# A change to a kernel

A Trainium2 kernel in raw Bass. Each change is traced through the code before it is run; then its result is given, and at the end why.

## The inputs

From the reference program:

~~~python
D_MODEL = 1024
BATCH = 1
SEQ = 512
DEPTH = 1
CHUNK = 64
EPS = 1e-6
A_HEADS = 8
A_HEAD_DIM = 64
A_WIDTH = A_HEADS * A_HEAD_DIM
A_LEFT_CHUNKS = 8
A_MAX_REL = 128
B_HEADS = 8
B_KEY_DIM = 64
B_VAL_DIM = 64
B_KWIDTH = B_HEADS * B_KEY_DIM
B_VWIDTH = B_HEADS * B_VAL_DIM
C_HEADS = 8
C_Q_RANK = 256
C_KV_RANK = 128
C_NOPE = 64
C_ROPE = 32
C_V = 64
C_WIDTH = C_HEADS * C_V
C_QBLOCK = 128
ROPE_BASE = 10000.0
N_BRANCH = 3
BRANCH_WIDTH = 512
D_FF = 4 * D_MODEL
IN_SPLIT_SIZES = (A_WIDTH, A_WIDTH, A_WIDTH,
                  B_KWIDTH, B_KWIDTH, B_VWIDTH, B_VWIDTH,
                  C_Q_RANK, C_KV_RANK, C_ROPE,
                  N_BRANCH * D_MODEL)
IN_COLS = sum(IN_SPLIT_SIZES)
DEPTH_2 = 2
Q_BLOCK = 128
N_MIXERS = 2
SB_HEADS = 16
SB_HEAD_DIM = D_MODEL // SB_HEADS
DIFF_HEADS = 8
DIFF_HEAD_DIM = D_MODEL // (2 * DIFF_HEADS)
DIFF_V_DIM = 2 * DIFF_HEAD_DIM
ROPE_THETA = 500000.0
ROT_DIM = DIFF_HEAD_DIM // 4
D_FF_2 = -(-8 * D_MODEL // (3 * 256)) * 256
def setup_inputs(seed=0):
    out = dict(first_inputs(seed))
    for name, value in second_inputs(seed + 1).items():
        if name != "x":
            out[name + "_2"] = value
    return out
def setup_inputs(seed=0):
    import zlib
    import numpy as np
    out = dict(_drawn_inputs(seed))
    spreads = {}
    factors = {'rel_bias': 3.809,
     'mla_q_norm_g': 8.0,
     'mla_kv_norm_g': 7.627,
     'attn_norm_2': 3.023,
     'q_norm_2': 8.0,
     'k_norm_2': 8.0,
     'lambda_q1_2': 4.648,
     'lambda_k1_2': 3.596,
     'lambda_q2_2': 3.644,
     'lambda_k2_2': 8.0,
     'sub_norm_2': 28.834,
     'ffn_norm_2': 3.21}
    for name, (base, spread) in spreads.items():
        noise = np.random.default_rng([zlib.crc32(name.encode()), seed]).standard_normal(out[name].shape)
        drawn = base * np.exp(spread * noise) if base else spread * noise
        out[name] = __import__('jax').numpy.asarray(drawn.astype(out[name].dtype))
    for name, factor in factors.items():
        out[name] = (out[name] * factor).astype(out[name].dtype)
    return out
~~~

## The kernel

This version passes the check below. Parts that the changes do not touch are left out, as marked.

~~~python
from contextlib import ExitStack
import numpy as np
import concourse.bass as bass
from concourse import mybir
ALU = mybir.AluOpType
ACT = mybir.ActivationFunctionType
F32 = mybir.dt.float32
F32R = mybir.dt.float32r
U32 = mybir.dt.uint32
I32 = mybir.dt.int32
AX = mybir.AxisListType.X
P = 128
# ... lines 13 to 28 left out
def const_array():
# ... lines 30 to 33 left out
    def put(n, v):
        c[:, CX[n]:CX[n] + v.shape[1]] = v
    put("ident", a == b)
    put("onesD", np.full((P, P), 1.0 / D))
    put("bd64", same / 64.0)
    put("ones128", np.full((P, P), 1.0 / 128))
    for lv in range(1, 7):
# ... lines 41 to 43 left out
        put(f"M{lv}", pairs.reshape(P, -1, 2, half)[:, :, 1, :].reshape(P, 32))
    put("M0", a % 64 == b[:, 0:64])
    put("AQ", -1.0 * (same & (a <= b)))
    put("AK", -1.0 * (same & (a > b)))
# ... lines 48 to 102 left out
                products, rest = t
                yield products, []
                if not ahead:
                    yield [], rest
                    rest = []
        owed += ratio
        while s and (owed >= 1 or not m):
            owed -= 1
            t = next(side, None)
            s = t is not None
            if s:
                yield t, rest
                rest = []
        yield [], rest
class Unit:
    def __init__(self, kind, w, k0, nk, c0, ncol, src, ev, **arg):
        self.kind, self.w, self.k0, self.nk, self.c0, self.ncol = kind, w, k0, nk, c0, ncol
        self.src, self.ev, self.arg = src, ev, arg
        self.n = ncol // P if kind == "rows" else 4
        self.chunks, self.banks = [], []
        self.done, self.act, self.dve, self.scaled = ([0] * self.n for _ in range(4))
        self.sig = self.tile = 0
    def keys(self):
        name, idx = self.w
        if self.kind == "rows":
            return [(name, idx, self.k0, self.nk, self.c0, self.ncol)]
        return [(name, idx, 2 * i, 2, self.c0, self.ncol) for i in range(4)]
    def end(self):
        return self.done[-1]
    def halved(self, j):
        return self.arg.get("halves") and j == self.n - 1
    def half_bank(self, j, half):
        return (self.banks[j], 4)[half]
def rows(w, k0, nk, c0, ncol, src, ev, **arg):
    return Unit("rows", w, k0, nk, c0, ncol, src, ev, **arg)
def cols(w, c0, ncol, src, ev, **arg):
    return Unit("cols", w, 0, 8, c0, ncol, src, ev, **arg)
PRODUCTS = (("A12", "B21"), ("A11", "B11"), ("A22", "T4"), ("S1", "T1"), ("S2", "T2"), ("S4", "B22"), ("S3", "T3"))
WEIGHT_PART = {n: i for i, n in enumerate(("A11", "A12", "A22", "A21", "S1", "S2", "S4", "S3"))}
TOKEN_SUMS = ("T1", "T2", "T3", "T4")
TOKEN_PARTS = {"B21": (4, 0), "B11": (0, 0), "B22": (4, 1)}
TOKEN_ORDER = ("B21", "B11", "B22")
class Seven:
    kind = "win"
    def __init__(self, w, c0, norm, stage, ev, **arg):
        self.w, self.c0, self.norm, self.stage, self.ev, self.arg = w, c0, norm, stage, ev, arg
        self.v = self.group = 0
        self.at = {}
    def product(self, k):
        return self.at[k]
    def banks(self):
        return ((4, 5), (6, 7))[self.v % 2]
    def tiles(self, role=0):
        i = (3 * self.group + role if self.ev != "relu2" else self.group) % 4
        return 2 * i, 2 * i + 1
class Attn:
    def __init__(self, name, heads, item0, X, TB, P1, PT):
        self.name, self.nt, self.item0 = name, 4 * heads, item0
        self.X, self.TB, self.P1, self.PT = X, TB, P1, PT
        self.e, self.w, self.t, self.o = 1, 2, 4, 5
    def i(self, i):
        return self.item0 + i + 1
    def pair(self, p):
        return self.item0 // 8 + p + 1
    def where(self, i):
        return i // 8, i % 8 // 2, i % 2
    def to(self, i):
        return self.PT[i // 8 % len(self.PT)][i % 2]
    def ends(self, n):
        return n // 8 if n % 8 == 7 and 0 <= n < self.nt else None
ATTN = {
    "A": Attn("A", 8, 0, (4, 5, 0, 1), (6,), (0, 1, 2, 3), (("F7", "F5"), ("F8", "F1"))),
    "C0": Attn("C0", 4, 32, (4, 5, 0), (6, 1), (4, 5, 6, 7), (("F7", "F2"),)),
    "C1": Attn("C1", 4, 48, (4, 5, 0), (6, 1), (4, 5, 6, 7), (("F7", "F2"),)),
}
class Diff:
    def __init__(self, g):
        self.g, self.P2, self.P1 = g, ((0, 1, 2), (0, 1, 2, 3))[g], ((3, 4), (4, 5))[g]
        self.PT = (("F8",) * 4, ("F8", "F0") * 2)[g]
    def X(self, i):
        return 0 if self.g and i and i % 2 == 0 else 4
    def late(self, i):
        return self.g == 0 or i == 1
    def ms(self, h):
        return 5 if self.g == 0 and h == 3 else 6
    def i(self, i):
        return 16 * self.g + i + 1
    def h(self, h):
        return 4 * self.g + h + 1
    def since(self, n, k):
        for h in range(4):
            if n == 4 * h + 7 + k + (h < 3):
                return h
DIFF = (Diff(0), Diff(1))
C_BANKS = (5, 0, 4)
C_HEADS = (("F1", "F3"), ("F4", "F0"))
SB_X, SB_T, SB_O = (4, 6), (6, 4), (0, 1)
GAIN_OF = ("mix", "ffn", "both", "ffn0", "attn1", "ffn1")
H_OF_NORM = (0, 2, 3, 4, 5, 6)
NORM_OF_H = {e: v for v, e in enumerate(H_OF_NORM)}
# ... lines 203 to 206 left out
class Plan:
# ... lines 208 to 226 left out
    def low(self):
# ... lines 228 to 239 left out
    def place(self, u):
        while len(u.banks) < u.n:
            u.banks.append(self.banks[self.turn % len(self.banks)])
            self.turn += 1
    def lead(self, units, a, b):
        for u in units:
            self.place(u)
            for j in range(u.n):
                rest = self.due()
                if b == u.nk:
                    first = self.split(units[0].chunks[0] + 2)
                    rest = first + self.ready(u, j) + (self.low() if j else []) + rest
                else:
                    rest = self.low() + rest
# ... lines 254 to 279 left out
    def dense(self, units, more=None, crossed=False, hold=0):
# ... lines 281 to 294 left out
        for u, piece in order:
            tick, extra = self.low() + self.due(), (more or {}).get(n, [])
# ... lines 297 to 300 left out
            self.place(u)
# ... lines 302 to 316 left out
            if u.kind == "cols" and piece[2] == 8:
                if piece[0] == 3:
                    tick.append(("ev", u))
                    if u.ev == "dq":
                        self.heads(u)
                tick += self.split(u.chunks[piece[0]] + 2)
            yield [("mm", u, *piece)], tick
        rest = self.due(True)
        if rest:
            yield [], rest
    def seven(self, u, k):
        first, i = [], u.product(k)
        if k in (2, 5):
            first.append(("wc", u, {2: 1, 5: 2}[k]))
        if k == 5:
            self.defer(1, "wc", u, 3)
        if k in (1, 4):
            first.append(("wcp", u, {1: 1, 4: 2}[k]))
        if i + 3 < 7 * (u.last + 1):
            first.append(("wo_hi", i + 3))
        if i + 2 < 7 * (u.last + 1):
            first.append(("wo_lo", i + 2))
        if k == 6 and u.v + 2 <= u.last:
            first += [("wq", self.wins[u.v + 2]), ("ws", self.wins[u.v + 2])]
        if k == 6:
            self.defer(1, "wc", u, 4)
            if u.ev == "gate":
                self.defer(1, "wsig", u, 0)
                self.defer(2, "wsig", u, 1)
                self.defer(3, "wf", u, 0)
                self.defer(4, "wf", u, 1)
            else:
                for t in range(2):
                    self.defer(1 + t, "wf", u, t)
                    self.defer(1 + t, "wf_hi", u, t)
                    self.defer(2 + t, "wf_lo", u, t)
        return first
    def preparation(self, v, stage, wins, tick):
        more, w = {}, wins[0].v
        last_up = self.last_up[stage]
        def put(n, *step):
            more.setdefault(n, []).append(step)
        put(tick + 3, "wq", wins[0])
        for m in range(8):
            put((13, 14, 15, 17, 18, 19, 21, 22)[m], "hn", v, stage, m)
        put(14, "ws", wins[0])
# ... lines 363 to 378 stand in the diff
        return more
    def run(self, ticks):
        for t in ticks:
            for part in t:
                self.steps.extend(part)
    def attn(self, a):
        for n in range(a.nt + a.o + 2):
            yield [("at", a, n)]
    def diff(self, d):
        for n in range(23):
            yield ([("df_soft", d, n - 1)] if d.g and 1 <= n < 17 else []) + [("df", d, n)]
            h = d.since(n, 1)
            if h is not None:
                yield [("df_norm", d, h)]
            if d.g == 0 and n < 16:
                yield [("df_soft", d, n)]
    def sb(self, g):
        for s in range(15):
            yield [("sb", g, s)]
    def hgrn(self):
        for _ in range(2):
            yield []
        for p in range(4):
            yield [("h_turn", p)]
        for tt in range(4):
            yield [("h_decay", tt)] + {2: [("h_sum", 0)], 3: [("h_part", 0, 1)]}.get(tt, [])
        exps = [(p, lv) for p in range(4) for lv in (1, 2, 3, 7, 4, 5, 6)]
        ends = []
        yield [("h_zero",), ("h_part", 0, 2), ("h_exp", *exps.pop(0))]
        yield [("h_weigh", 0, 1), ("h_part", 0, 3), ("h_exp", *exps.pop(0))]
        weigh = [(0, 2)]
        for p in range(4):
            for lv in range(8):
                tick = [("h_weigh", *w) for w in weigh]
                weigh = []
                part = {1: (p, 4), 2: (p, 5), 3: (p, 6), 4: (p + 1, 1), 5: (p + 1, 2), 7: (p + 1, 3)}.get(lv)
                if part is not None and part[0] < 4:
                    tick.append(("h_part", *part))
                if lv == 3 and p < 3:
                    tick.append(("h_sum", p + 1))
                if ends:
                    tick.append(ends.pop(0))
                if lv < 7:
                    tick.append(("h_score", p, lv))
                    if lv == 2:
                        tick.append(("h_state", p))
# ... lines 425 to 450 left out
        yield [("c_rope",)]
        yield from steps(0)
        second, a = steps(1), ATTN["C0"]
        for i, tick in enumerate(self.attn(a)):
            yield tick + (second.pop(0) if i >= a.nt else [])
        yield from second
        yield from self.attn(ATTN["C1"])
    @property
    def gates(self):
        return [u for u in self.wins if u.ev == "gate"]
    def gate_up(self, n, y):
        out = []
        for m in range(0, 8, 2):
            gates = [rows(("w_in", 0), 0, 8, 4000 + n * 1024 + (m + j) * P, P, ("h", 0), "gate", at=n * 8 + m + j)
                     for j in range(2)]
            up = rows(("w_branch", n), 0, 4, m * P, 256, (y, 0), "up", n=n, m=m, gates=gates)
            self.ups += [(up, 0), (up, 1)]
            out += gates + [up]
        return out
    def out(self, w, k0, nk, src, norm=None, **arg):
        ncol = 1024 // nk
        return [rows(w, k0, nk, c0, ncol, src, "out", m=c0 // P, norm=norm, **arg) for c0 in range(0, D, ncol)]
    def make(self):
        win, win2a, win2b = ("w_in", 0), ("w_in_2", 0), ("w_in_2", 1)
        h0, h1 = ("h", 0), ("merged", 1)
        uA = [rows(win, 0, 8, j * P, P, h0, "qcopy", to="F0", j=j) for j in range(4)]
        uA += [rows(win, 0, 8, 512 + j * P, P, h0, "kcopy", to="F2", j=j) for j in range(4)]
        uA += [cols(win, 1024, 512, h0, "vcopy", to="F3")]
        uB = [rows(win, 0, 8, 1536 + j * P, P, h0, "bq", j=j, wk=4 + j) for j in range(4)]
        uB += [rows(win, 0, 8, 3072 + j * P, P, h0, "bg", j=j, wk=4 + j) for j in range(4)]
        uF = [cols(win, 2048, 512, h0, "bf"), cols(win, 2560, 512, h0, "vcopy", to="F0")]
        uGA = self.gate_up(0, "yA")
        uC = [cols(win, 3584, 416, h0, "c")]
        uGB = self.gate_up(1, "yB")
        uGC = self.gate_up(2, "yC")
        uO = self.out(("w_out", 0), 0, 8, h1, norm=1, add=True)
        ff1, ff2a, ff2b = [], [], []
        tile, self.f_tile = 0, []
        self.wins, self.last_up, self.sequence = [], [], []
        for c in range(8):
            self.f_tile.append(tile)
            up = [rows(("w_ff1", 0), 0, 8, c * 512 + j * P, P, ("h", 2), "relu2", f=c, j=j, tile=tile + j) for j in range(4)]
            if c > 1:
                up = [Seven(("w_ff1", 0), c * 512 + j * P, 1, 0, "relu2", f=c, j=j, tile=tile + j) for j in (0, 2)]
            ff1.append((up, self.out(("w_ff2", 0), 4 * c, 4, ("f", c), norm=2 if c == 7 else None)))
            tile += 4
        for idx, ff, e, norm in ((0, ff2a, 4, 4), (1, ff2b, 6, None)):
# ... lines 498 to 509 stand in the diff
                ff.append((up, self.out(("w_down_2", idx), k0, nj, ("f", f), norm=norm if c == 5 else None,
                                        ship=idx == 1 and c == 5)))
                tile += nj
        ff2b[5][1][-1].arg["halves"] = True
        uq, uk, uv, ud = [], [], [], []
        for g in range(2):
            f = ("F0", "F2", "F3") if g == 0 else ("F4", "F6", "F8")
            uq.append([rows(win2a, 0, 8, g * 512 + j * P, P, ("h", 3), "qcopy", to=f[0], j=j) for j in range(4)])
            uk.append([rows(win2a, 0, 8, 1024 + g * 512 + j * P, P, ("h", 3), "kcopy", to=f[1], j=j) for j in range(4)])
            uv.append([cols(win2a, 2048 + g * 512, 512, ("h", 3), "vcopy", to=f[2])])
            q, k, v = ("F1", "F3", "F4") if g == 0 else ("F6", "F2", "F7")
            ud.append([cols(win2b, g * 512, 512, ("h", 5), "dq", raw="F0", to=q, at=2 * g),
                       cols(win2b, 1024 + g * 512, 512, ("h", 5), "dq", raw="F5", to=k, at=2 * g + 1),
                       cols(win2b, 2048 + g * 512, 512, ("h", 5), "vcopy", to=v)])
        uoS = [self.out(("w_out_2", 0), 4 * g, 4, (f"yS{g}", 0), norm=3 if g else None) for g in range(2)]
        uoD = [self.out(("w_out_2", 1), 4 * g, 4, (f"yD{g}", 0), norm=5 if g else None) for g in range(2)]
        self.uA, self.uB, self.uF, self.uGA, self.uC, self.uGB, self.uGC, self.uO = uA, uB, uF, uGA, uC, uGB, uGC, uO
        self.ff1, self.ff2a, self.ff2b, self.uq, self.uk, self.uv, self.ud = ff1, ff2a, ff2b, uq, uk, uv, ud
        self.uoS, self.uoD = uoS, uoD
        def chain(ff):
            out = list(ff[0][0])
            out += [u for u in ff[1][0] if u.kind == "rows"] + ff[0][1] + [u for u in ff[1][0] if u.kind == "win"]
            for c in range(2, len(ff)):
                n = len(ff[c][0]) // 2
                out += ff[c][0][:n] + ff[c - 1][1][:2] + ff[c][0][n:] + ff[c - 1][1][2:]
            return out + ff[-1][1]
        for stage, ff in enumerate((ff1, ff2a, ff2b)):
            own = [u for u in chain(ff) if u.kind == "win"]
            for n, u in enumerate(own):
                u.v, u.group = len(self.wins), n if stage == 0 else n // 2
                self.wins.append(u)
            for u in own:
                u.last, u.others = own[-1].v, own
            for u, after in zip(chain(ff), chain(ff)[1:]):
                if u.kind == "win":
                    self.sequence += [(u, k) for k in range(7) if k not in u.at]
                    for n, (x, k) in enumerate(self.sequence):
                        x.at[k] = n
                    if after.kind == "win":
                        self.sequence[-1:] = [(after, 0), (u, 6)]
                        after.at[0], u.at[6] = len(self.sequence) - 2, len(self.sequence) - 1
            self.last_up.append([u for up, _ in ff for u in up if u.kind == "rows"][-1])
            turn = 0
            for _, outs in ff:
                for u in outs:
                    while len(u.banks) < u.n:
# ... lines 556 to 604 left out
        def gated(v, stage, tick=7):
            more = roots(v, tick=tick)
            for n, steps in self.preparation(v, stage, [u for u in self.wins if u.stage == stage], tick).items():
# ... lines 608 to 713 left out
SEMS = """pos gain con con2 x0 x1 x2 x3 bias xr0 xr1 xr2 xr3 cw out raw0 raw1
# ... lines 715 to 725 left out
    hn t_s t_hi t_lo b_hi b_lo wq0 wq1 w_s wo_hi wo_lo w_mm w_cp w_c w_sig w_f""".split()
class Once:
    def __init__(self, e, S):
        self.e, self.S, self.seen = e, S, {}
# ... lines 730 to 733 left out
class Memory:
    def __init__(self, nc, ctx):
# ... lines 736 to 738 left out
        self.hh, self.hl = sb("hh", 8 * T, F32R), sb("hl", 8 * T, F32R)
# ... lines 740 to 758 left out
        self.ps = ctx.enter_context(nc.psum_tensor("ps", [P, 8 * T], F32))
# ... lines 760 to 817 left out
    def operand(self, i):
        s = i % 4
        if s < 2:
            return [self.wx[:, 1024 * n + 512 * s:1024 * n + 512 * s + 512].rearrange("p (k c) -> p k c", k=4) for n in range(2)]
        cs = slice(256 + 128 * (s - 2), 384 + 128 * (s - 2))
        return [b[:].rearrange("p (k t) -> p k t", k=8)[:, 0:4, cs] for b in (self.hh, self.hl)]
    def weight_part(self, v, name):
        n = WEIGHT_PART[name]
        return self.Q[v % 2][:, 512 * n:512 * n + 512]
# ... lines 827 to 833 left out
    def tokens(self, name):
        if name in TOKEN_PARTS:
            return [self.token_part(b[:], name) for b in (self.hh, self.hl)]
        return [self.token_sum(b, TOKEN_SUMS.index(name)) for b in (self.sums_high, self.sums_low)]
# ... lines 838 to 933 left out
def tensor_program(pe, S, B, plan):
# ... lines 935 to 950 left out
    def mm_rows(u, a, b):
        j, hi, lo = a // u.nk, *B.chunk(u, 0)
# ... lines 953 to 959 left out
        for k in ks:
            at.wait_ge(*src_ready(plan, u.src, k)[0])
            pe.matmul(out, hi[:, k, cs], B.tile(u.src, k)[0], start=k == 0, stop=False)
        at.wait_ge(*(("w_open_lo", u.chunks[0] + 1) if opened else ("w_lo", u.chunks[0] + 1)))
        for k in ks:
            pe.matmul(out, lo[:, k, cs], B.tile(u.src, k)[0], start=False, stop=False)
        for k in ks:
            at.wait_ge(*src_ready(plan, u.src, k)[1])
            last = pe.matmul(out, hi[:, k, cs], B.tile(u.src, k)[1], start=False, stop=k == u.nk - 1)
# ... lines 969 to 971 left out
    def mm_cols(u, i, a, b):
        hi, lo = B.chunk(u, i)
        at.wait_ge("w_hi", u.chunks[i] + 1)
        at.wait_ge("w_lo", u.chunks[i] + 1)
        for n in range(a, b):
            kk, tt = n // 4, n % 4
            k = 2 * i + kk
            if k == 0:
                empty(u.banks[tt])
            out = B.bank[u.banks[tt]][:, 0:u.ncol]
            high, low = src_ready(plan, u.src, k)
            ts = slice(k * T + tt * P, k * T + tt * P + P)
            at.wait_ge(*high)
            pe.matmul(out, B.hh[:, ts], hi[:, kk, :], start=k == 0, stop=False)
            pe.matmul(out, B.hh[:, ts], lo[:, kk, :], start=False, stop=False)
            at.wait_ge(*low)
            last = pe.matmul(out, B.hl[:, ts], hi[:, kk, :], start=False, stop=k == 7)
            if k == 7:
                last.then_inc(S["mm"], 1)
                emptied[u.banks[tt]] = plan.freed(u, tt)
        if b == 8 and i < 3:
            last.then_inc(S["mm"], 1)
    def mm_half(u, a, b):
        j, half, hi, lo = a // u.nk, a % u.nk // 2, *B.chunk(u, 0)
        at.wait_ge("w_hi", u.chunks[0] + 1)
        at.wait_ge("w_lo", u.chunks[0] + 1)
        cs, ts = slice(j * P, (j + 1) * P), slice(256 * half, 256 * half + 256)
        empty(u.half_bank(j, half))
        out = B.bank[u.half_bank(j, half)][:, ts]
        for k in range(u.nk):
            high, low = src_ready(plan, u.src, k)
            at.wait_ge(*high)
            at.wait_ge(*low)
            pe.matmul(out, hi[:, k, cs], B.tile(u.src, k)[0][:, ts], start=k == 0, stop=False)
            pe.matmul(out, lo[:, k, cs], B.tile(u.src, k)[0][:, ts], start=False, stop=False)
            last = pe.matmul(out, hi[:, k, cs], B.tile(u.src, k)[1][:, ts], start=False, stop=k == u.nk - 1)
        last.then_inc(S["mm"], 1)
    def seven(u, k):
        i, (p, q), half = u.product(k), u.banks(), u.v % 2
        if k == 0:
            empty(q)
        elif k == 1:
            empty(p)
        elif k == 2:
            at.wait_ge("w_cp", 2 * u.v + 1)
        elif k == 4:
            at.wait_ge("w_c", 4 * u.v + 1)
        elif k == 5:
            empty(3)
        elif k == 6:
            at.wait_ge("w_c", 4 * u.v + 2)
        first, second = slice(0, 256), slice(256, 512)
        out = {0: B.bank[q][:, first], 2: B.bank[q][:, first], 3: B.bank[q][:, second],
               5: B.bank[3][:, second if half else first]}.get(k, B.bank[p][:, first])
        (hi, lo), (high, low), name = B.operand(i), B.tokens(PRODUCTS[k][1]), PRODUCTS[k][1]
        ready = TOKEN_ORDER.index(name) + 1 + 3 * u.stage if name in TOKEN_ORDER else TOKEN_SUMS.index(name) + 1 + 4 * u.stage
        at.wait_ge("wo_hi", i + 1)
        at.wait_ge("b_hi" if name in TOKEN_ORDER else "t_hi", ready)
        for n in range(4):
            pe.matmul(out, hi[:, n, :], high[:, n, :], start=n == 0 and k not in (4, 6), stop=False, skip_group_check=True)
        at.wait_ge("b_lo" if name in TOKEN_ORDER else "t_lo", ready)
        for n in range(4):
            pe.matmul(out, hi[:, n, :], low[:, n, :], start=False, stop=False, skip_group_check=True)
        at.wait_ge("wo_lo", i + 1)
        for n in range(4):
            last = pe.matmul(out, lo[:, n, :], high[:, n, :], start=False, stop=n == 3, skip_group_check=True)
        last.then_inc(S["w_mm"], 1)
        if k == 5:
            emptied[3] = (("w_c", 4 * u.v + 3),)
        elif k == 6:
            emptied[p], emptied[q] = (("w_c", 4 * u.v + 4),), (("w_cp", 2 * u.v + 2),)
    def mm(u, i, a, b):
        if u.kind == "rows" and u.halved(a // u.nk):
            mm_half(u, a, b)
        elif u.kind == "rows":
            mm_rows(u, a, b)
        else:
            mm_cols(u, i, a, b)
    def stat(v):
        bank, ones = empty(7), B.const("onesD")
        at.wait_ge("con", 16)
        at.wait_ge("n_add", 7 * v + 7)
        pe.matmul(bank[:], ones, B.W[0][:], start=True, stop=True).then_inc(S["n_st"], 1)
        emptied[7] = (("n_r", 2 * v + 1),)
        if v == 2:
            bank = empty(6)
            at.wait_ge("fin_add", 7)
            pe.matmul(bank[:], ones, B.fin(0), start=True, stop=True).then_inc(S["fin_st"], 1)
            emptied[6] = (("fin_t", 1),)
    def column(v):
        bank = empty(6)
        at.wait_ge(*root_ready(H_OF_NORM[v]))
        for tt in range(4):
            last = pe.matmul(bank[:, tt:tt + 1], B.W[8][:, tt * P:(tt + 1) * P], ident[:, 0:1], start=True, stop=True)
        last.then_inc(S["n_ct"], 1)
        emptied[6] = (("n_c", COLUMN_OF[v] + 1),)
    def attn_scores(a, i):
        p, qt, hf = a.where(i)
        nk, qs = (qt + 1) * P, slice(qt * P, (qt + 1) * P)
        b = a.X[i % len(a.X)]
        bank = empty(b)
        if a.name == "A":
            for name, n in plan.freed(plan.uA[p], 0) + plan.freed(plan.uA[4 + p], 0):
                at.wait_ge(name, n)
            rr = slice(64 * hf, 64 * hf + 64)
# ... lines 1077 to 1350 left out
def scalar_program(act, S, B, plan, load_table, gains):
# ... lines 1352 to 1365 left out
    def split(n):
# ... lines 1367 to 1370 left out
        act.copy(B.wh[s][:, 0:nk * ncol], B.raw[s][:, 0:nk * ncol]).then_inc(S["w_hi"], 1)
    def open_part(n, i):
        cs = open_columns(i)
        at.wait_ge(f"raw{n}", 16)
        act.copy(B.wh[n][:, cs], B.raw[n][:, cs]).then_inc(S["w_hi" if i else "w_open"], 1)
# ... lines 1376 to 1402 left out
    def merge(m):
        if m >= 4:
            at.wait_ge("mm", plan.uGC[-1].end())
        at.wait_ge("x_add", 8 + m + 1)
        act.copy(B.tile(("merged", 1), m)[0], B.xt(m)).then_inc(S["h_hi"], 1)
    def ev(u, *js):
        if u.ev in ("bq", "bg", "gate", "fgate"):
            return sigmoid(u)
        for j in js or range(u.n):
# ... lines 1412 to 1421 left out
            elif u.ev == "relu2":
                n = u.arg["tile"]
                at.wait_ge("ev_d", u.dve[j])
                if n >= 4:
                    at.wait_ge("f_hi", n - 3)
                    at.wait_ge("f_lo", n - 3)
                act.activation(B.W[4 + n % 4][:], B.W[n % 4][:], ACT.Square).then_inc(S["ev_a"], 1)
                at.wait_ge("ev_a", u.act[j])
                high(u, 4 + n % 4)
            elif u.ev == "fup":
                at.wait_ge("ev_d", u.dve[0])
                high(u, u.arg["wk"])
            elif u.ev == "out" and u.arg["norm"] is not None:
                at.wait_ge("ev_d", u.dve[j])
                normed_high(u.arg["norm"], u.arg["m"] + j)
    def ev_low(u, j):
        squares(u.arg["norm"], u.arg["m"] + j)
    def high(u, w):
        js = slice(u.arg["j"] * T, (u.arg["j"] + 1) * T)
        act.copy(B.pair(("f", u.arg["f"]))[0][:, js], B.W[w][:]).then_inc(S["f_hi"], 1)
    def sigmoid(u):
        bank = B.bank[u.banks[0]]
        if u.ev == "gate":
            w = B.W[u.arg["at"] % 4]
            bank = w
        else:
            w = B.W[u.arg["wk"]]
            if "before" in u.arg:
                at.wait_ge("ev_d", u.arg["before"].dve[0])
                if u.ev == "fgate":
                    at.wait_ge("f_lo", u.arg["before"].arg["tile"] + 1)
        at.wait_ge("ev_s", u.scaled[0])
        act.activation(w[:], bank[:], ACT.Exp, scale=-1.0).then_inc(S["ev_a"], 1)
        if u.ev == "fgate":
            sig2(u)
            sig3(u)
    def sig_tile(u):
        return B.W[u.arg["at"] % 4 if u.ev == "gate" else u.arg["wk"]]
    def sig2(u):
        at.wait_ge("ev_a", u.act[0])
        act.activation(sig_tile(u)[:], sig_tile(u)[:], ACT.Ln, bias=one).then_inc(S["sig"], 1)
    def sig3(u):
        at.wait_ge("sig", u.sig - 1)
        act.activation(sig_tile(u)[:], sig_tile(u)[:], ACT.Exp, scale=-1.0).then_inc(S["sig"], 1)
    def weight_high(i):
        u, k = plan.sequence[i]
        name = PRODUCTS[k][0]
        if i >= 4:
            at.wait_ge("w_mm", i - 3)
        if name[0] == "A":
            at.wait_ge(f"wq{u.v % 2}", 16 * (u.v // 2 + 1))
        else:
            at.wait_ge("w_s", 4 * u.v + WEIGHT_PART[name] - 3)
        if i == 7 * u.others[0].v + 2:
            at.wait_ge("mm", plan.last_up[u.stage].end())
        act.copy(B.operand(i)[0], B.weight_part(u.v, name).rearrange("p (k c) -> p k c", k=4)).then_inc(S["wo_hi"], 1)
    def token_high(stage, k):
        at.wait_ge("t_s", 4 * stage + k + 1)
        act.copy(B.token_sum(B.sums_high, k), B.token_sum(B.sums, k)).then_inc(S["t_hi"], 1)
    def part_high(stage, i, last_up):
        at.wait_ge("hn", 8 * stage + 8)
        at.wait_ge("mm", last_up.end())
        act.copy(B.token_part(B.hh[:], TOKEN_ORDER[i]), B.token_part(B.Q[1][:], TOKEN_ORDER[i])).then_inc(S["b_hi"], 1)
    def seven_sigmoid(u, t):
        to, n = B.W[u.tiles(1)[t]], 3 * (2 * plan.gates.index(u) + t)
        if u.group:
            at.wait_ge("w_f", 2 * (u.v - 2) + 2)
        else:
            at.wait_ge("f_hi", u.others[1].arg["tile"])
            at.wait_ge("f_lo", u.others[1].arg["tile"])
        at.wait_ge("w_c", 4 * u.v + 3 + t)
        act.activation(to[:], B.W[u.tiles()[t]][:], ACT.Exp, scale=-1.0).then_inc(S["w_sig"], 1)
        at.wait_ge("w_sig", n + 1)
        act.activation(to[:], to[:], ACT.Ln, bias=one).then_inc(S["w_sig"], 1)
        at.wait_ge("w_sig", n + 2)
        act.activation(to[:], to[:], ACT.Exp, scale=-1.0).then_inc(S["w_sig"], 1)
    def seven_copy(u, n):
        q = B.bank[u.banks()[1]]
        a, b = (B.W[i] for i in u.tiles(2 if u.ev == "up" else 0))
        if n == 1:
            if u.ev == "up" and u.group:
                at.wait_ge("w_f", 2 * (u.v - 2) + 2)
            else:
                tiles, back = [x.arg["tile"] for x in u.others if "tile" in x.arg], u.group - (4 if u.ev == "relu2" else 2)
                free = tiles[back] + 2 if back >= 0 else tiles[0]
                at.wait_ge("f_hi", free)
                at.wait_ge("f_lo", free)
            at.wait_ge("w_mm", u.product(0) + 1)
            act.copy(a[:, 0:256], q[:, 0:256]).then_inc(S["w_cp"], 1)
        else:
            at.wait_ge("w_mm", u.product(3) + 1)
            act.copy(b[:], q).then_inc(S["w_cp"], 1)
    def seven_high(u, t):
        j = u.arg["j"] + t
        at.wait_ge("w_f", 2 * u.v + t + 1)
        act.copy(B.pair(("f", u.arg["f"]))[0][:, j * T:(j + 1) * T],
                 B.W[u.tiles(2 if u.ev == "up" else 0)[t]][:]).then_inc(S["f_hi"], 1)
    def bf(u, i):
        k = B.f4("F1")
        if i < 2:
            for n in (2 * i, 2 * i + 1):
                at.wait_ge("bf_m", n + 1)
                act.activation(B.W[4 + n][:], B.W[4 + n][:], ACT.Exp, scale=-1.0).then_inc(S["bf_e"], 1)
                at.wait_ge("bf_e", 2 * n + 1)
                act.activation(B.W[4 + n][:], B.W[4 + n][:], ACT.Ln, bias=one).then_inc(S["bf_e"], 1)
        else:
# ... lines 1528 to 1530 left out
    def attn(a, n):
# ... lines 1532 to 1545 left out
        if p is not None:
# ... lines 1547 to 1549 left out
            act.copy(B.R[0][:, ys], B.bank[7][:]).then_inc(S["at_yh"], 1)
    def turned(a, i):
# ... lines 1552 to 1556 left out
        act.copy(dst, src).then_inc(S["at_p"], 1)
    def diff(d, n):
        h = d.since(n, 3)
        if h is not None:
            at.wait_ge("df_y", d.h(h))
            act.copy(B.R[2 * d.g][:, h * T:(h + 1) * T], B.W[7 + h % 2][:]).then_inc(S["df_yh"], 1)
# ... lines 1563 to 1577 left out
    def diff_copy(d, i):
# ... lines 1579 to 1586 left out
        act.copy(B.f4(d.PT[h])[:, 0:qt + 1, qt * P:(qt + 1) * P], src).then_inc(S["df_p"], 1)
# ... lines 1588 to 1596 left out
    def h_sum(p):
# ... lines 1598 to 1603 left out
        act.copy(B.h_sums(p), B.bank[6][:]).then_inc(S["hg_cp"], 1)
# ... lines 1605 to 1622 left out
        act.activation(B.h_parts(), B.h_squares(), ACT.Ln, bias=eps, scale=1.0).then_inc(S["hg_r"], 1)
        at.wait_ge("hg_r", 2 * p + 1)
        act.activation(w, w, ACT.Exp, scale=-0.5).then_inc(S["hg_r"], 1)
    def h_low(p):
        at.wait_ge("hg_d", 2 * p + 2)
        to = B.R[2][:, p * T:(p + 1) * T].rearrange("p (t c j) -> p t c j", c=2, j=64)
        act.copy(to, B.h_tokens()).then_inc(S["yb_h"], 1)
# ... lines 1630 to 1648 left out
    def c_heads(g, h, n, name):
        if h % 2:
# ... lines 1651 to 1654 left out
            act.copy(B.F[name][0:96, h * T:(h + 1) * T], B.bank[(6, 1)[h % 2]][0:96, :]).then_inc(S["c_kta"], 1)
    def c_qt(g, h):
        c_heads(g, h, 0, C_HEADS[g][0])
    def c_kv(g, tt):
# ... lines 1659 to 1663 left out
        act.copy(B.c_heads("F2", tt)[:, :, 0:64], src[:, :, 0:64]).then_inc(S["c_ka"], 1)
    def c_kt(g, h):
        c_heads(g, h, 1, C_HEADS[g][1])
    def sb(g, s):
        if g == 0 and s == 0:
            load_table(SIGMOID)
        if 2 <= s < 14:
# ... lines 1671 to 1674 left out
            act.copy(B.sb_turned(v)[:, :, 0:n], B.two_banks(SB_T[g])[:, :, 0:n]).then_inc(S["sb_p"], 1)
        if 3 <= s and s % 3 == 2:
            v, p, _ = sb_item(g, s - 3)
            at.wait_ge("sb_o", v + 1)
            act.copy(B.R[2 * g][:, p * T:(p + 1) * T], B.bank[SB_O[p % 2]][:]).then_inc(S["sb_yh"], 1)
# ... lines 1680 to 1708 left out
    todo = {"begin": begin, "late": late, "split": split, "open": open_part, "first": first, "sq": sq, "root": root, "root2": root2, "merge": merge, "at": attn, "df": diff, "df_soft": diff_soft, "df_norm": diff_norm,
# ... lines 1710 to 1712 left out
            "wo_hi": weight_high, "t_hi": token_high, "b_hi": part_high, "wsig": seven_sigmoid, "wcp": seven_copy, "wf_hi": seven_high}
# ... lines 1714 to 1716 left out
def vector_program(dve, S, B, plan):
    at = Once(dve, S)
    x_done = {}
    def low(lo, src, hi, name):
        dve.tensor_tensor(lo, src, hi.bitcast(F32), ALU.subtract).then_inc(S[name], 1)
# ... lines 1722 to 1775 left out
    def split_low(n):
# ... lines 1777 to 1780 left out
        low(B.wl[s][:, 0:nk * ncol], B.raw[s][:, 0:nk * ncol], B.wh[s][:, 0:nk * ncol], "w_lo")
# ... lines 1782 to 1785 left out
    def open_part(n, i):
        cs = open_columns(i)
        at.wait_ge(*(("w_hi", n + 1) if i else ("w_open", n + 1)))
        low(B.wl[n][:, cs], B.raw[n][:, cs], B.wh[n][:, cs], "w_lo" if i else "w_open_lo")
# ... lines 1790 to 1817 left out
    def merge(m):
        hi, lo = B.tile(("merged", 1), m)
        at.wait_ge("h_hi", 8 + m + 1)
        low(lo, B.xt(m), hi, "h_lo")
# ... lines 1822 to 1851 left out
            elif u.ev == "c" and j % 2 == 0:
                at.wait_ge("n_c", 1)
                at.wait_ge("mm", u.done[j])
                dve.tensor_scalar(B.F["F4"][:, j * 416:(j + 1) * 416], bank[:, 0:416], B.column(0)[:, j:j + 1], None,
                                  ALU.mult).then_inc(S["ev_d"], 1)
            elif u.ev == "gate":
                n = u.arg["at"]
                if n >= 4:
                    before, i = plan.ups[n - 4]
                    at.wait_ge("ev_d", before.dve[i])
                    if before.arg["n"]:
                        at.wait_ge("x_add", plan.x_added[before.arg["n"], before.arg["m"] + i])
                scale(u, j, B.W[n % 4])
            elif u.ev == "relu2":
                n = u.arg["tile"]
                if n >= 4:
                    at.wait_ge("ev_a", plan.tile_unit[n - 4].act[0])
                at.wait_ge(*root_ready(u.src[1]))
                at.wait_ge("mm", u.done[j])
                dve.scalar_tensor_tensor(out=B.W[n % 4][:], in0=bank[:], scalar=0.0, in1=B.W[8][:], op0=ALU.max,
                                         op1=ALU.mult).then_inc(S["ev_d"], 1)
                tile_low(u, B.W[4 + n % 4])
            elif u.ev == "fgate":
                scale(u, j, bank)
            elif u.ev == "fup":
                w = B.W[u.arg["wk"]]
                scale(u, j, bank)
                at.wait_ge("ev_d", u.arg["gate"].dve[0])
                at.wait_ge("ev_s", u.scaled[j])
                dve.tensor_tensor(w[:], bank[:], w[:], ALU.mult).then_inc(S["ev_d"], 1)
                tile_low(u, w)
            elif u.ev == "up":
                ev_up(u, j, bank)
            elif u.ev == "out":
                ev_out(u, j, bank)
    def ev3(u):
        bank, w = B.bank[u.banks[0]], B.W[u.arg["wk"]]
        at.wait_ge("ev_s", u.scaled[0])
        at.wait_ge("sig", u.sig)
        dve.tensor_tensor(w[:], bank[:], w[:], ALU.mult).then_inc(S["ev_d"], 1)
    def ev_low(u, j):
        normed_low(u.arg["norm"], u.arg["m"] + j)
    def tile_low(u, w):
        hi, lo = B.pair(("f", u.arg["f"]))
        js = slice(u.arg["j"] * T, (u.arg["j"] + 1) * T)
        at.wait_ge("f_hi", u.arg["tile"] + 1)
        low(lo[:, js], w[:], hi[:, js], "f_lo")
    def weight_low(i):
        u, k = plan.sequence[i]
        name = PRODUCTS[k][0]
        hi, lo = B.operand(i)
        at.wait_ge("wo_hi", i + 1)
        low(lo, B.weight_part(u.v, name).rearrange("p (k c) -> p k c", k=4), hi, "wo_lo")
    def normed(v, stage, m):
        at.wait_ge("n_r", 2 * v + 2)
        at.wait_ge("h_hi", 8 * H_OF_NORM[v] + m + 1)
        dve.scalar_tensor_tensor(out=B.normed()[:, m, :], in0=B.xt(m), scalar=B.gain_of(v, m), in1=B.W[8][:],
                                 op0=ALU.mult, op1=ALU.mult).then_inc(S["hn"], 1)
    def token_sums(stage, k):
        hn, out = B.normed(), B.token_sum(B.sums, k)
        first, second = slice(0, 256), slice(256, 512)
        at.wait_ge("hn", 8 * stage + (8 if k else 4))
        a, b = {0: (hn[:, 0:4, second], hn[:, 0:4, first]), 1: (hn[:, 4:8, second], B.token_sum(B.sums, 0)),
                2: (hn[:, 4:8, second], hn[:, 0:4, second]), 3: (hn[:, 4:8, first], B.token_sum(B.sums, 1))}[k]
        if k % 2:
            at.wait_ge("t_s", 4 * stage + k)
        dve.tensor_tensor(out, a, b, ALU.subtract).then_inc(S["t_s"], 1)
    def token_low(stage, k):
        at.wait_ge("t_s", 4 * stage + 4)
        at.wait_ge("t_hi", 4 * stage + k + 1)
        low(B.token_sum(B.sums_low, k), B.token_sum(B.sums, k), B.token_sum(B.sums_high, k), "t_lo")
    def part_low(stage, i):
        at.wait_ge("b_hi", 3 * stage + i + 1)
        hi, lo = B.tokens(TOKEN_ORDER[i])
        low(lo, B.token_part(B.Q[1][:], TOKEN_ORDER[i]), hi, "b_lo")
    def combine(u, n):
        p = B.bank[u.banks()[0]]
        r, v = B.bank[3][:, 256:512] if u.v % 2 else B.bank[3][:, 0:256], u.v
        a, b = (B.W[i] for i in u.tiles(2 if u.ev == "up" else 0))
        if n == 1:
            at.wait_ge("w_cp", 2 * v + 1)
            at.wait_ge("w_mm", u.product(1) + 1)
            dve.tensor_tensor(a[:, 0:256], p[:, 0:256], a[:, 0:256], ALU.add).then_inc(S["w_c"], 1)
        elif n == 2:
            at.wait_ge("w_cp", 2 * v + 2)
            at.wait_ge("w_mm", u.product(4) + 1)
            dve.tensor_tensor(a[:, 256:512], p[:, 0:256], b[:, 256:512], ALU.add).then_inc(S["w_c"], 1)
        elif n == 3:
            at.wait_ge("w_mm", u.product(5) + 1)
            at.wait_ge("w_c", 4 * v + 2)
            dve.tensor_tensor(a[:, 256:512], r, a[:, 256:512], ALU.add).then_inc(S["w_c"], 1)
        else:
            at.wait_ge("w_mm", u.product(6) + 1)
            halves = b[:].rearrange("p (h t) -> p h t", h=2)
            dve.tensor_tensor(halves, p[:, 0:256].unsqueeze(1).to_broadcast([P, 2, 256]), halves, ALU.add).then_inc(S["w_c"], 1)
    def seven_value(u, t):
        at.wait_ge("w_c", 4 * u.v + 3 + t)
        if u.ev == "relu2":
            w = B.W[u.tiles()[t]]
            dve.scalar_tensor_tensor(out=w[:], in0=w[:], scalar=0.0, in1=w[:], op0=ALU.max, op1=ALU.mult).then_inc(S["w_f"], 1)
        elif u.ev == "gate":
# ... lines 1953 to 1959 left out
    def seven_low(u, t):
        (hi, lo), j = B.pair(("f", u.arg["f"])), u.arg["j"] + t
        js = slice(j * T, (j + 1) * T)
        at.wait_ge("f_hi", u.arg["tile"] + t + 1)
        low(lo[:, js], B.W[u.tiles(2 if u.ev == "up" else 0)[t]][:], hi[:, js], "f_lo")
# ... lines 1965 to 2020 left out
    def attn(a, n):
# ... lines 2022 to 2028 left out
        if p is not None:
# ... lines 2030 to 2032 left out
            low(B.R[1][:, ys], B.bank[7][:], B.R[0][:, ys], "at_yl")
# ... lines 2034 to 2058 left out
    def diff(d, n):
# ... lines 2060 to 2068 left out
        if h is not None:
            hs = slice(h * T, (h + 1) * T)
            at.wait_ge("df_yh", d.h(h))
            low(B.R[2 * d.g + 1][:, hs], B.W[7 + h % 2][:], B.R[2 * d.g][:, hs], "df_yl")
# ... lines 2073 to 2155 left out
    def h_low(p):
        ps = slice(p * T, (p + 1) * T)
        at.wait_ge("yb_h", p + 1)
        to, high = (B.R[i][:, ps].rearrange("p (t c j) -> p t c j", c=2, j=64) for i in (3, 2))
        low(to, B.h_tokens(), high, "yb_l")
# ... lines 2161 to 2184 left out
    def sb(g, s):
# ... lines 2186 to 2197 left out
        if 3 <= s and s % 3 == 2:
# ... lines 2199 to 2201 left out
            low(B.R[2 * g + 1][:, ys], B.bank[SB_O[p % 2]][:], B.R[2 * g][:, ys], "sb_yl")
# ... lines 2203 to 2214 left out
    todo = {"late": late, "late2": late2, "split_low": split_low, "open": open_part, "first": first, "add": add, "root": root, "root2": root2, "xfin": xfin, "column": column,
            "merge": merge, "ev": ev, "ev_low": ev_low, "ev_half": ev_half, "ev2": ev2, "ev3": ev3, "bf": bf, "at": attn, "df": diff, "df_soft": diff_soft, "h_turn": h_turn, "h_decay": h_decay, "h_part": h_part, "h_weigh": h_weigh, "h_state": h_state, "h_query": h_query,
            "h_score": h_score, "h_fin": h_fin, "h_low": h_low, "c_norm": c_norm, "c_turn": c_turn, "c_qt": c_qt, "c_kv": c_kv,
            "c_kt": c_kt, "sb": sb, "dn_sum": dn_sum, "dn_mul": dn_mul, "wo_lo": weight_low, "hn": normed, "t_sum": token_sums, "t_lo": token_low,
            "b_lo": part_low, "wc": combine, "wf": seven_value, "wf_lo": seven_low}
# ... lines 2220 to 2222 left out
def gpsimd_program(pool, S, B, plan):
# ... lines 2224 to 2255 left out
    def weight_sums(u):
        at.wait_ge(f"wq{u.v % 2}", 16 * (u.v // 2 + 1))
        for out, a, b, op in (("S1", "A21", "A22", ALU.add), ("S2", "S1", "A11", ALU.subtract),
                              ("S4", "A12", "S2", ALU.subtract), ("S3", "A11", "A21", ALU.subtract)):
            alone()
            pool.tensor_tensor(B.weight_part(u.v, out), B.weight_part(u.v, a), B.weight_part(u.v, b), op).then_inc(S["w_s"], 1)
# ... lines 2262 to 2388 left out
def sync_program(sp, S, B, plan, dram):
# ... lines 2390 to 2442 left out
    def seven(u):
        if u.v - u.others[0].v >= 2:
            at.wait_ge("wo_lo", plan.wins[u.v - 2].product(6) + 1)
        elif u.v % 2:
            at.wait_ge("t_s", 4 * u.stage + 4)
            at.wait_ge("b_lo", 3 * u.stage + 3)
# ... lines 2449 to 2459 left out
    S = {n: ctx.enter_context(nc.semaphore(n)) for n in SEMS}
    B = Memory(nc, ctx)
# ... lines 2462 to 2521 left out
~~~

## The check

Each version is built for the chip and then run in the instruction-level simulator with its race detector on. The run must end, and the outputs must be finite and agree with the reference within bounds. A version can fail by a data race, a semaphore race, a deadlock, NaN or inf, wrong values, a read of memory that it has not written, or a refusal by the build. The simulator fills memory that was never written with NaN and refuses most reads of bytes that still belong to an earlier tile.

## Change 1, to the kernel above

~~~diff
--- before.py
+++ after.py
@@ -363,16 +363,16 @@
         for k in range(4):
             put((21, 24, 26, 28)[k], "t_sum", stage, k)
             put((25, 26, 28, 30)[k], "t_hi", stage, k)
-        end = 32 if stage == 0 else 48
+        end = 32
         for k in range(4):
-            put((29, 33, 34, 35)[k] if stage == 0 else (30, 33, 37, 41)[k], "t_lo", stage, k)
+            put((29, 31, 36, 38)[k], "t_lo", stage, k)
         put(29, "wo_hi", 7 * w)
         put(31, "wo_lo", 7 * w)
         put(30, "wo_hi", 7 * w + 1)
         put(end - 1, "wo_lo", 7 * w + 1)
         for i in range(3):
             put(end + i, "b_hi", stage, i, last_up)
-            put(end + 1 + i + (3 if stage == 0 else 0), "b_lo", stage, i)
+            put(end + 1 + i, "b_lo", stage, i)
         put(end + 4, "wq", wins[1])
         put(end + 4, "ws", wins[1])
         put(end + 3, "wo_hi", 7 * w + 2)
@@ -498,12 +498,12 @@
             for c in range(6):
                 up, k0, nj, f = [], max(4 * c - 2, 0), 4 if c else 2, 8 + 6 * idx + c
                 self.f_tile.append(tile)
-                for j in range(nj if c < 2 else 0):
+                for j in range(2 if c == 1 else nj if c == 0 else 0):
                     c0, wk = (k0 + j) * P, (k0 + j) % 8
                     gate = rows(("w_gate_2", idx), 0, 8, c0, P, ("h", e), "fgate", wk=wk)
                     up += [gate, rows(("w_up_2", idx), 0, 8, c0, P, ("h", e), "fup", gate=gate, wk=wk, f=f, j=j,
                                       tile=tile + j)]
-                for j in ((), (), (0, 2))[min(c, 2)]:
+                for j in ((), (2,), (0, 2))[min(c, 2)]:
                     c0 = (k0 + j) * P
                     gate = Seven(("w_gate_2", idx), c0, e - 1, 1 + idx, "gate")
                     up += [gate, Seven(("w_up_2", idx), c0, e - 1, 1 + idx, "up", gate=gate, f=f, j=j, tile=tile + j)]
~~~

### Trace

1. The hunks in order.
 - `end` becomes 32 for every stage; it places `b_hi`, `b_lo`, `wq`, `ws`, `wo_hi` and `wo_lo`.
 - `t_lo` moves to ticks 29, 31, 36, 38.
 - `b_lo` moves to `end + 1 + i`.
 - Chunk c = 1 of the two gated stages gets rows units for j = 0, 1 only.
 - The same chunk gains one `Seven` gate/up pair at j = 2. This touches the numbering `u.v`, Q[v%2], the operand slots, W tiles, banks 3 to 7, and the `w_*`, `wo_*` and `f_*` semaphores.

2. Is `end` = 32 the right count? Stage 0 has 8 rows units before its first outs and used 32, four ticks a unit. The gated stages had 6 pairs, 12 units, 48 ticks. Now there are 4 pairs, 8 units, 32 ticks, so `end` falls just after `last_up` again. `part_high` also holds `at.wait_ge("mm", last_up.end())`, so its writes to hh are ordered whatever the tick.

3. Can the moved `t_lo` and `b_lo` deadlock? On Vector, `t_sum` is at 21, 24, 26, 28 and `t_lo` at 29 to 38. Its `t_s` wait for 4 is met by the step at 28. `t_hi` at 25 to 30 on Scalar waits only for `t_s`. `b_lo` at 33, 34, 35 waits for `b_hi` at 32, 33, 34, which waits for `hn` and the matmuls. No edge runs backwards. Q[1] is reloaded by `seven` on Sync only after `t_s` is 4·stage+4 and `b_lo` is 3·stage+3, which covers its readers.

4. The W tiles of the new group. With c = 1 the rows use wk = 2, 3; group 0 uses W0 to W5. `seven_copy` and `seven_sigmoid` wait for `f_hi` and `f_lo` at the group's first tile, in stage-local terms 4, so all four rows tiles are finished. Group 1's gate takes W6, W7 and then W0, W1; the sigmoid waits `w_f` for `2 * (u.v - 2) + 2`, after group 0's gate value.

5. The chain now runs gate, up, gate, up without outs between, so an up is followed by a gate. The swap `self.sequence[-1:] = [(after, 0), (u, 6)]` handles any two neighbours, and their banks alternate (4, 5) and (6, 7). `empty(q)` and `empty(p)` wait for the unit two earlier, set in its k == 6 branch. Nothing here forms a visible cycle.

6. The numbering. Stage 0 has chunks 2 to 7 with two units each: 12, v = 0..11. Stage 1 had 4 chunks of 4, 16 units, so stage 2 began at v = 28. Stage 1 now has 2 + 16 = 18, v = 12..29, and stage 2 begins at v = 30. Parity stays even, so Q[0] still comes first and Q[1] still holds the normed tokens.

7. Does the operand slot stay aligned as well? `operand(i)` uses `s = i % 4`: slots 0 and 1 lie in `wx`, slots 2 and 3 in hh and hl, k 0 to 3, columns 256 to 511. The first i of a stage is 7·w. Stage 0: 0, slot 0. Stage 1: 84, slot 0. Stage 2 before the change: 196, slot 0. After it: 210, and 210 % 4 = 2. So operands 210 and 211 go to hh and hl, and 212 to `wx`.

8. What orders that write against hh's readers? `weight_high` guards only `if i == 7 * u.others[0].v + 2`, here i = 212, which now lands in `wx`. For i = 210 it waits `w_mm` 207, a product of stage 1, and `wq0` for the weights. Neither concerns the stage's rows matmuls.

9. The steps are `put(29, "wo_hi", 7 * w)` and `put(30, "wo_hi", 7 * w + 1)`, while rows units run to tick 31. `last_up` reads `B.tile(u.src, k)`, all eight k over 512 tokens, so hh k 0..3 columns 256..511 too. Scalar's `act.copy` to hh and Vector's `wo_lo` write to hl at 31 both precede the `last_up` wait in `b_hi` at 32. The Trainium skill's overview says engines run in parallel and synchronize only through semaphores.

10. Earlier evictions on Scalar at ticks up to 29 wait for earlier units' results, not for the `mm` of the up unit issued in ticks 28 to 31. Its reads stay unordered with the overwrite.

11. Forecast: stage 1 should run through. In stage 2 the first two weight operands overwrite live activations in hh and hl with no semaphore between them and the reading matmuls. The race detector should name this; wrong values would follow from the same bytes.

Verdict before the run: it fails with a data race (chance of passing: 4 in 100).

### Result

The version failed with a data race.

~~~text
RaceCondition: Single-core race (core 0)
WRITE(hh) without proper synchronization with prior op READ(hh) which is PE instruction #9443, but this WRITE is only synchronized with PE instructions through #9440.
Prior Instruction I-11623 :  PE Matmult wait:S[w_lo]>=218 out=[dt.float32@ps_set+512:[[4096, 128], [1, 512]]] in=[dt.float32r@hh_set:[[4096, 128], [1, 512]], dt.float32r@wl1_set:[[1024, 128], [1, 128]]] start_tensor_calc=False stop_tensor_calc=False tile_size=(128, 128) tile_position=(0, 0) 
Current Instruction I-22277 : ACT TensorCopy wait:S[wq0]>=256 out=[dt.float32r@hh_set+256:[[4096, 128], [512, 4], [1, 128]]] in=[dt.float32@Q0_set+512:[[4096, 128], [1, 512]]]  update:S[wo_hi]++1
~~~

## Trying a fix

Steps 7 to 10 found this fault. `wq0>=256` is 16 * (30 // 2 + 1), so v = 30, i = 210; `Q0_set+512` is A12, `hh_set+256` slot 2. PE #9443 is a rows matmul that reads hh. A repair must start each stage in slot 0, with the ring wait adjusted at the boundary; `last_up` waits at ticks 29 and 30 could block Scalar.

~~~diff
--- before.py
+++ after.py
@@ -1024,5 +1024,5 @@
         out = {0: B.bank[q][:, first], 2: B.bank[q][:, first], 3: B.bank[q][:, second],
                5: B.bank[3][:, second if half else first]}.get(k, B.bank[p][:, first])
-        (hi, lo), (high, low), name = B.operand(i), B.tokens(PRODUCTS[k][1]), PRODUCTS[k][1]
+        (hi, lo), (high, low), name = B.operand(i - 7 * u.others[0].v), B.tokens(PRODUCTS[k][1]), PRODUCTS[k][1]
         ready = TOKEN_ORDER.index(name) + 1 + 3 * u.stage if name in TOKEN_ORDER else TOKEN_SUMS.index(name) + 1 + 4 * u.stage
         at.wait_ge("wo_hi", i + 1)
@@ -1468,5 +1468,5 @@
         name = PRODUCTS[k][0]
         if i >= 4:
-            at.wait_ge("w_mm", i - 3)
+            at.wait_ge("w_mm", max(i - 3, 7 * u.others[0].v))
         if name[0] == "A":
             at.wait_ge(f"wq{u.v % 2}", 16 * (u.v // 2 + 1))
@@ -1475,5 +1475,5 @@
         if i == 7 * u.others[0].v + 2:
             at.wait_ge("mm", plan.last_up[u.stage].end())
-        act.copy(B.operand(i)[0], B.weight_part(u.v, name).rearrange("p (k c) -> p k c", k=4)).then_inc(S["wo_hi"], 1)
+        act.copy(B.operand(i - 7 * u.others[0].v)[0], B.weight_part(u.v, name).rearrange("p (k c) -> p k c", k=4)).then_inc(S["wo_hi"], 1)
     def token_high(stage, k):
         at.wait_ge("t_s", 4 * stage + k + 1)
@@ -1900,5 +1900,5 @@
         u, k = plan.sequence[i]
         name = PRODUCTS[k][0]
-        hi, lo = B.operand(i)
+        hi, lo = B.operand(i - 7 * u.others[0].v)
         at.wait_ge("wo_hi", i + 1)
         low(lo, B.weight_part(u.v, name).rearrange("p (k c) -> p k c", k=4), hi, "wo_lo")
~~~

Operands 210 and 211 now go to `wx`; 212 is the first in hh, where the `last_up` guard stands. All three users of `operand` shift alike. Slot 0 was last used by product 208, so `w_mm` 210 orders its reuse; every counted product belongs to the earlier stage, so no cycle arises. The remaining risk is a left-out line that assumes the last operands of stage 1 lie in hh, or a later fault in stage 2. Chance of passing: 85 in 100.

The patched version passed the check.

The run bears out the restart of the slots at each stage; the patched version was not run on a chip. The patch cures the fault and keeps the change. "A repair must start each stage in slot 0" is too strong: later `wo_hi` and `wo_lo` steps with an earlier guard could also serve. The raised `w_mm` count adds no order: through `seven_high`, `seven_value` and `combine`, Scalar already follows the last product of stage 1.

## Why change 1 failed

Here stage 0 starts at index 0, so a slot taken as `i % 4` from the running index keeps its place in a stage only while every later stage starts at a multiple of four. In the passing kernel the stages started at 0, 84 and 196, so the guard at offset 2 met the first slot in `hh`. A chip could compute wrong values too: engines synchronize only through semaphores, so Scalar could overwrite activations still being read.

The trace in hindsight. The forecast was right, by the real cause. Steps 7 to 9 decided it and hold: base 210, slot 2, and the guard left at 212. The message confirms operand 210 on the `hh` side; it does not name the matching overwrites by operand 211 and in `hl`. The patched version keeps the new ticks, chain order and W-tile use, so the conclusions of steps 2 to 5 held there under the simulator.

To carry over. When a change alters how many units precede a stage, recompute every buffer slot taken modulo a running global index. Check that each guard keyed to an offset within the stage still meets the slot it was written to protect.
